# Two-layer trunk: state-space mixer, windowed attention, feed-forward blocks and norms

A Trainium2 kernel in raw Bass, and a series of changes to it. Each change is traced through the code, then its result is given.

The printed part is mainly the state-space mixer, which takes 64 groups in eight batches of four pairs. Pool builds the turn tables and read matrices, PE makes transposes, lag kernels, state additions and outputs in PSUM banks, DVE rotates and scans the states, and ACT evacuates banks, applies the GELU and rounds the results into `glu_high`. SP spreads the lag kernels through DRAM into `k_toep` and loads weights, while outputs pass through `y_dram` into `y_feat`. Buffers rotate over two or three slots by batch, and tensors of closed scopes share SBUF bytes with later ones. Order between engines comes from counted semaphores, each raised by an instruction that ends the work or comes after it.

## The inputs

The reference program's inputs, by name, type and shape:

~~~text
x: float32 [1, 512, 1024]
meta_tokens: float32 [16, 1024]
ln_mix: float32 [2, 1024]
ln_ffn: float32 [2, 1024]
ssm_lam_re: float32 [1, 64, 64]
ssm_lam_im: float32 [1, 64, 64]
ssm_log_dt: float32 [1, 64]
ssm_b_re: float32 [1, 64, 64, 16]
ssm_b_im: float32 [1, 64, 64, 16]
ssm_c_re: float32 [1, 64, 16, 64]
ssm_c_im: float32 [1, 64, 16, 64]
ssm_d: float32 [1, 1024]
ssm_w_glu_a: float32 [1, 1024, 1024]
ssm_w_glu_b: float32 [1, 1024, 1024]
attn_w_qkv: float32 [1, 1024, 1536]
attn_b_qkv: float32 [1, 1536]
attn_sinks: float32 [1, 16]
attn_w_o: float32 [1, 1024, 1024]
attn_b_o: float32 [1, 1024]
ffn_w_gate: float32 [2, 1024, 2816]
ffn_w_up: float32 [2, 1024, 2816]
ffn_w_down: float32 [2, 2816, 1024]
ln_f: float32 [1024]
~~~

## The kernel

This version passes the check below. Parts that the changes do not touch are left out, as marked.

~~~python
import math
from contextlib import ExitStack
import concourse.bass as bass
from concourse import mybir
F32 = mybir.dt.float32
F32R = mybir.dt.float32r
ALU = mybir.AluOpType
ACT = mybir.ActivationFunctionType
AX_X = mybir.AxisListType.X
P = 128
D = 1024
KB = D // P
SEQ, META = 512, 16
L = SEQ + META
HALF = L // 2
EPS = 1e-5
GROUPS, GROUP, STATE = 64, 16, 64
T = P // GROUP
C = L // T
CS = C - 1
PAIRS = GROUPS // 2
BATCHES = 8
TA = 8
PB = PAIRS // BATCHES
GB = 2 * PB
LOG2E = 1.0 / math.log(2.0)
ROUND = 1.5 * 2.0 ** 23
TWO_PI_HIGH = 6.28125
TWO_PI_LOW = 2 * math.pi - TWO_PI_HIGH
PI_BELOW = 3.1415925
LAM_NAMES = ("lam_bar_re", "lam_bar_im", "w_re", "w_im", "decay", "turn_re", "turn_im")
HEADS, KV_HEADS, HD = 16, 4, 64
CHUNK = 64
QB = 2 * CHUNK
BLOCKS = SEQ // QB
BAND = 2 * CHUNK
WIN = META + BAND
WINDOWS = SEQ // CHUNK - 1
HALVES = ((0, 0), (0, 1), (1, 0), (1, 1))
ROWS = 32
STEPS = KV_HEADS * BLOCKS
GLU_EARLY = 6
FIRST_QUERIES = 3
QUERY_STEPS = 2 * (KB - FIRST_QUERIES)
WO_STEPS = {QUERY_STEPS + i: (i % 2, 2 * (i // 2)) for i in range(STEPS - QUERY_STEPS)}
WO_EARLY = 2 * (len(WO_STEPS) // 2)
SCALE = 1.0 / math.sqrt(HD)
FF = -(-8 * D // (3 * 256)) * 256
FB = FF // P
DOWN_TILES = ((0, 6), (6, 6), (12, 5), (17, 5))
QUAD_GLU, N_GLU = 0, 4
QUAD_UP = (4, 28)
N_UP = FB // 2
QUAD_DOWN = (QUAD_UP[0] + N_UP, QUAD_UP[1] + N_UP)
N_DOWN = 4
QUAD_KV = QUAD_DOWN[0] + 2 * N_DOWN
QUAD_Q = QUAD_KV + 1
QUAD_WO = QUAD_Q + 2
assert QUAD_WO + 2 == QUAD_UP[1]
VEC = {"ln_ffn0": 0, "ln_mix1": 8, "ln_ffn1": 16, "ln_f": 24, "b_o": 32, "b_qkv": 40}
VECS = 52
STREAM_LINE, STREAM_SHIFT = 512, 256
FIRST = 256
def trunk(nc, x, meta_tokens, ln_mix, ln_ffn, lam_re, lam_im, log_dt, b_re, b_im, c_re, c_im,
          ssm_d, w_glu_a, w_glu_b, w_qkv, b_qkv, sinks, w_o, b_o, w_gate, w_up, w_down, ln_f, out):
    ctx = ExitStack()
    with ctx:
        def sb(name, shape, dt=F32, scope=ctx, align=32):
            return scope.enter_context(nc.sbuf_tensor(name, shape, dt, align_bytes=align))
        def streamed(name, shape, scope=ctx):
            sb(name + "_shift", [P, STREAM_SHIFT // 4], scope=scope, align=STREAM_LINE)
            return sb(name, shape, F32R, scope=scope)
        def sem(name):
            return ctx.enter_context(nc.semaphore(name))
# ... lines 75 to 91 left out
        banks = ctx.enter_context(nc.psum_tensor("banks", [P, 8, 512], F32))
        y_dram = nc.dram_tensor("y_dram", (BATCHES, T, GROUP, GB, C), F32, kind="Internal").ap()
        k_dram = nc.dram_tensor("k_dram", (BATCHES, PB, 2, GROUP, 2 * T - 1, GROUP), F32, kind="Internal").ap()
# ... lines 95 to 104 left out
        gain_diag = sb("gain_diag", [2 * GROUP, PAIRS, GROUP], scope=early)
        table_t = sb("table_t", [P, 2, PAIRS, TA // 2], scope=early)
        early.close()
        gate = sb("gate", [P, 2, L])
# ... lines 109 to 116 left out
        after_mixer = ExitStack()
        glu_high = streamed("glu_high", [P, KB, L], scope=after_mixer)
        glu_low = streamed("glu_low", [P, KB, L], scope=after_mixer)
        s5 = ExitStack()
        loaded = ExitStack()
        braw = {k: sb("raw_" + k, [PAIRS, 2 * STATE * GROUP], scope=loaded) for k in ("b_re", "b_im", "c_re", "c_im")}
        loaded.close()
        inj = sb("inj", [P, PB, 2, T, GROUP], scope=s5)
        inj_t = sb("inj_t", [P, PB, 2, T, GROUP], scope=s5)
        read = sb("read", [P, 3, 2, PB, T + 1, GROUP], scope=s5)
        read_t = sb("read_t", [P, PB, T, GROUP], scope=s5)
        k_lag = sb("k_lag", [P, 2, T, GROUP], scope=s5)
        k_toep = sb("k_toep", [P, 2, GB, P], scope=s5)
        turn = sb("turn", [P, 2, 2, PB, CS], scope=s5)
        turn_t = sb("turn_t", [P, 2, PB, TA, TA], scope=s5)
        decay_row = sb("decay_row", [P, 2, PB, CS], scope=s5)
        rows_only = ExitStack()
        u_row = sb("u_row", [C, 2, 16, T, GROUP], scope=rows_only)
        rows_only.close()
        zt = sb("zt", [P, 2, PB, CS], scope=s5)
        state = sb("state", [P, 2, 2, PB, CS], scope=s5)
        y_act = sb("y_act", [P, 2, GB, C], scope=s5)
        y_feat = sb("y_feat", [P, 2, T, C], scope=s5)
        inj_T = sb("inj_T", [P, PB, 2, P], scope=s5)
        u_state = sb("u_state", [P, GROUPS, C], scope=s5)
        nat = {k: sb("nat_" + k, [P, PAIRS, GROUP], scope=s5) for k in ("b_re", "b_im", "c_re", "neg_c_im")}
        bbar_pair = sb("bbar_pair", [P, 2, PAIRS, 2 * GROUP], scope=s5)
        lam_t = sb("lam_t", [P, len(LAM_NAMES), PAIRS], scope=s5)
        powr = sb("powr", [P, 2, T + 1, PAIRS], scope=s5)
        fine = sb("fine", [P, 2, PAIRS, TA + 1], scope=s5)
        coarse = sb("coarse", [P, 2, PAIRS, TA + 1], scope=s5)
        pow_t = sb("pow_t", [P, 2, 4, PAIRS], scope=s5)
        s5.close()
        after_mixer.close()
        att = ExitStack()
# ... lines 152 to 205 left out
        res_t, res_copied, u_normed, u_tr, u_copied = sem("res_t"), sem("res_copied"), sem("u_normed"), sem("u_tr"), sem("u_copied")
        coarse_ready, rows_cleared, side_ready, starts_ready = sem("coarse_ready"), sem("rows_cleared"), sem("side_ready"), sem("starts_ready")
        inj_ready, inj_tr, inj_copied = sem("inj_ready"), sem("inj_tr"), sem("inj_copied")
        turn_ready, read_ready = sem("turn_ready"), sem("read_ready")
        v_ready, k_ready, k_copied, zeros_made = sem("v_ready"), sem("k_ready"), sem("k_copied"), sem("zeros_made")
        d_ready, state_ready, y_ready, gelu_ready, y_placed, y_stored, bbar_placed = sem("d_ready"), sem("state_ready"), sem("y_ready"), sem("gelu_ready"), sem("y_placed"), sem("y_stored"), sem("bbar_placed")
        gt_rounded, gt_split, pairs_cleared = sem("gt_rounded"), sem("gt_split"), sem("pairs_cleared")
        fine_ready, powers_ready, k_stored, zeros_stored = sem("fine_ready"), sem("powers_ready"), sem("k_stored"), sem("zeros_stored")
        kv_scaled, kv_ready, pads_cleared, v_tr, v_rows_ready = sem("kv_scaled"), sem("kv_ready"), sem("pads_cleared"), sem("v_tr"), sem("v_rows_ready")
# ... lines 215 to 219 left out
        def power_view():
            return banks[:, 5, :].rearrange("p (r i t) -> p r i t", i=2, t=T)
        def state_banks():
            return banks[:, 2:4, 0:PB * CS]
        def parts_of(n):
            return [(0, FIRST, 512 - FIRST), (FIRST, L - FIRST, 0)] if n == L else [(META, SEQ, 0)]
        def bank_view(first, n):
            if n != L:
                return banks[:, first, 0:SEQ]
            return banks[:, first:first + 2, :].rearrange("p b c -> p (b c)")[:, 512 - FIRST:512 - FIRST + L]
        def tokens_of(ap, n):
            return ap if n == L else ap[:, META:L]
        def layer_rows(full, short, m, n):
            return rows(full, m, 0, L) if n == L else rows(short, m, 0, SEQ)
        def cols(ap, n):
            return ap.rearrange("p (h c) -> p h c", h=2) if n == L else ap[:, META:L]
        def norm_tiles(n):
            return (88, 6, 0) if n == L else (128, 4, META)
        def rows(ap, m, a=0, e=L):
            return ap[:, m, a:e] if isinstance(m, int) else ap[:, bass.ds(m, 1), a:e].rearrange("p o c -> p (o c)")
        def gain_of(name, m):
            return vecs[:, VEC[name] + m:VEC[name] + m + 1] if isinstance(m, int) else vecs[:, bass.ds(m + VEC[name], 1)]
        def rstd_banks(n):
            return banks[:, 6:8, 0:HALF] if n == L else banks[:, 7, :]
        def scores_of(s):
            b0 = 2 + 2 * (s % 2)
            return banks[:, b0:b0 + 2, 0:2 * WIN].rearrange("p h (c k) -> p h c k", c=2)
        def meta_of(s):
            b0 = 2 + 2 * (s % 2)
            return banks[0:2 * ROWS, b0:b0 + 2, 2 * WIN:2 * WIN + P]
        def heads_out(o, s):
            kv, b = s // BLOCKS, s % BLOCKS
            return o[:, 2 * kv:2 * kv + 2, b * QB:(b + 1) * QB].rearrange("p j (c q) -> p c j q", c=2)
        @block.sync
        def _(sp):
            def load_tile(quad, tile, src, rows=KB, wait=True):
                if wait:
                    sp.wait_ge(w_split, 4 * quad + 2 * tile - 2)
                sp.dma_start(raw[:, tile, 0:rows, :], src).then_inc(raw_loaded[tile], 16)
            def by_rows(w):
                return w.rearrange("(k p) n -> p k n", p=P)
            def place_lags(b):
                sp.wait_ge(k_copied, b + 1)
                sp.dma_start(k_dram[b, :, :, :, T - 1:, :].rearrange("r j q t c -> (r j q) (t c)"),
                             k_lag[:, b % 2].rearrange("p t c -> p (t c)")).then_inc(k_stored, 16)
                if b == 0:
                    sp.wait_ge(zeros_stored, 16)
                if b >= 2:
                    sp.wait_ge(y_ready, b - 1)
                sp.wait_ge(k_stored, 16 * (b + 1))
                for s in range(T):
                    sp.dma_start(
                        k_toep[(T - 1 - s) * GROUP:(T - s) * GROUP, b % 2],
                        k_dram[b, :, :, :, T - 1 - s:2 * T - 1 - s, :].rearrange("r j q t c -> q (r j) (t c)"),
                    ).then_inc(toep_placed, 16)
# ... lines 275 to 281 left out
            for i in range(4):
                if i == 2:
                    for n, (k, w) in enumerate((("c_re", c_re), ("c_im", c_im))):
                        for j in range(2):
                            sp.dma_start(braw[k][:].rearrange("r (q j n) -> r q j n", q=GROUP, j=2)[:, :, j, :],
# ... lines 287 to 300 left out
            for i in range(N_GLU):
                if i == 1:
                    sp.wait_ge(zeros_made, 1)
                    sp.dma_start(k_dram.rearrange("b r j q t c -> (b r j q) (t c)")[:, 0:(T - 1) * GROUP].rearrange("(p m) n -> p m n", p=P),
                                 k_toep[:, 0, 0:BATCHES, 0:(T - 1) * GROUP]).then_inc(zeros_stored, 16)
                    place_lags(0)
                    for b in range(BATCHES):
                        if b + 1 < BATCHES:
                            place_lags(b + 1)
                load_tile(i, 0, by_rows(w_glu_b[0])[:, :, 2 * P * i:2 * P * (i + 1)], wait=i > 0)
                if i == 1:
                    b = BATCHES - 1
                    sp.wait_ge(y_stored, 16 * BATCHES)
                    sp.wait_ge(gt_split, b - 1)
                    for g in range(GB // 2, GB):
                        sp.dma_start(y_feat[g * GROUP:(g + 1) * GROUP, b % 2],
                                     y_dram[b, :, :, g, :].rearrange("s q c -> q s c")).then_inc(y_placed, 16)
                load_tile(i, 1, by_rows(w_glu_a[0])[:, :, 2 * P * i:2 * P * (i + 1)], wait=i > 0)
            def load_ffn(layer):
                with sp.Fori(0, N_UP, 1) as i:
                    load_tile(QUAD_UP[layer] + i, 0, by_rows(w_gate[layer])[:, :, bass.ds(i * (2 * P), 2 * P)])
                    load_tile(QUAD_UP[layer] + i, 1, by_rows(w_up[layer])[:, :, bass.ds(i * (2 * P), 2 * P)])
                with sp.Fori(0, N_DOWN, 1) as i:
                    for t, (k0, nk) in enumerate(DOWN_TILES):
                        load_tile(QUAD_DOWN[layer] + 2 * i + t // 2, t % 2,
                                  by_rows(w_down[layer])[:, k0:k0 + nk, bass.ds(i * (2 * P), 2 * P)], rows=nk)
# ... lines 327 to 346 left out
        def _(pool):
            steps = [0]
            def step(ins):
                ins.then_inc(pool_step, 1)
                steps[0] += 1
                pool.wait_ge(pool_step, steps[0])
# ... lines 353 to 365 left out
            def cmul(dr, di, ar, ai, br, bi, t0, t1):
                nc.gpsimd.tensor_tensor(dr, ar, br, ALU.mult)
                nc.gpsimd.tensor_tensor(t0, ai, bi, ALU.mult)
                nc.gpsimd.tensor_tensor(di, ar, bi, ALU.mult)
                step(nc.gpsimd.tensor_tensor(t1, ai, br, ALU.mult))
                nc.gpsimd.tensor_tensor(dr, dr, t0, ALU.subtract)
                step(nc.gpsimd.tensor_tensor(di, di, t1, ALU.add))
            def turns(b):
                pr = slice(b * PB, (b + 1) * PB)
                if b >= 2:
                    pool.wait_ge(state_ready, b - 1)
                if b >= 1:
                    pool.wait_ge(turn_ready, b)
                shape = [P, PB, TA, TA]
                fr, fi = (fine[:, i, pr, 0:TA].unsqueeze(2).to_broadcast(shape) for i in range(2))
                gr, gi = (coarse[:, i, pr, 0:TA].unsqueeze(3).to_broadcast(shape) for i in range(2))
                tr, ti = (turn[:, b % 2, i, :, 0:TA * TA].rearrange("p r (a f) -> p r a f", f=TA) for i in range(2))
                nc.gpsimd.tensor_tensor(tr, gr, fr, ALU.mult)
                nc.gpsimd.tensor_tensor(turn_t[:, 0], gi, fi, ALU.mult)
                nc.gpsimd.tensor_tensor(ti, gr, fi, ALU.mult)
                step(nc.gpsimd.tensor_tensor(turn_t[:, 1], gi, fr, ALU.mult))
                nc.gpsimd.tensor_tensor(tr, tr, turn_t[:, 0], ALU.subtract)
                nc.gpsimd.tensor_tensor(ti, ti, turn_t[:, 1], ALU.add).then_inc(turn_ready, 1)
            def reads(b):
                pr = slice(b * PB, (b + 1) * PB)
                if b >= 3:
                    pool.wait_ge(y_ready, b - 2)
                rr, ri = read[:, b % 3, 0], read[:, b % 3, 1]
                cr = nat["c_re"][:, pr, :].unsqueeze(2)
                ci = nat["neg_c_im"][:, pr, :].unsqueeze(2)
                shape = [P, PB, T, GROUP]
                lr = powr[:, 0, 1:T + 1, pr].rearrange("p t r -> p r t").unsqueeze(3).to_broadcast(shape)
                li = powr[:, 1, 1:T + 1, pr].rearrange("p t r -> p r t").unsqueeze(3).to_broadcast(shape)
                crb, cib = cr.to_broadcast(shape), ci.to_broadcast(shape)
                nc.gpsimd.tensor_tensor(rr[:, :, 1:, :], crb, lr, ALU.mult)
                step(nc.gpsimd.tensor_tensor(read_t[:], cib, li, ALU.mult))
                nc.gpsimd.tensor_tensor(rr[:, :, 1:, :], rr[:, :, 1:, :], read_t[:], ALU.add)
                step(nc.gpsimd.tensor_tensor(ri[:, :, 1:, :], cib, lr, ALU.mult))
                step(nc.gpsimd.tensor_tensor(read_t[:], crb, li, ALU.mult))
                nc.gpsimd.tensor_tensor(ri[:, :, 1:, :], ri[:, :, 1:, :], read_t[:], ALU.subtract).then_inc(read_ready, 1)
            pool.wait_ge(nat_copied, 4)
            nc.gpsimd.memset(k_toep[:, 0], 0.0).then_inc(zeros_made, 1)
            pool.wait_ge(powers_ready, 1)
            reads(0)
            pool.wait_ge(fine_ready, 1)
            for tab, first in ((coarse, fine[:, :, :, TA]),):
                nc.gpsimd.memset(tab[:, 0, :, 0:1], 1.0)
                nc.gpsimd.memset(tab[:, 1, :, 0:1], 0.0)
                step(nc.gpsimd.tensor_copy(tab[:, :, :, 1], first))
                k = 1
                while k < TA:
                    shape = [P, PAIRS, k]
                    cmul(tab[:, 0, :, k + 1:2 * k + 1], tab[:, 1, :, k + 1:2 * k + 1], tab[:, 0, :, 1:k + 1], tab[:, 1, :, 1:k + 1],
                         tab[:, 0, :, k:k + 1].to_broadcast(shape), tab[:, 1, :, k:k + 1].to_broadcast(shape),
                         table_t[:, 0, :, 0:k], table_t[:, 1, :, 0:k])
                    k *= 2
            nc.gpsimd.memset(table_t[:, 0, 0:1, 0:1], 0.0).then_inc(coarse_ready, 1)
            pool.wait_ge(nat_ready, 1)
            turns(0)
            for b in range(1, BATCHES):
                turns(b)
                reads(b)
            def norm(index, n):
                tt, nt, _ = norm_tiles(n)
                pool.wait_ge(mean_taken, index + 1)
                nc.gpsimd.tensor_tensor(rstd[0:tt, 0:nt], mean_sq[0:tt, 0:nt], neg_half[0:tt, 0:nt],
                                        ALU.pow).then_inc(rstd_ready, 1)
            def feed_forward(layer, n, it0):
                a, e = (0, L) if n == L else (META, L)
                with pool.Fori(0, N_UP, 1) as i:
                    for j in range(2):
                        pool.wait_ge(gate_ready, 2 * i + (2 * it0 + j + 1))
                        nc.gpsimd.tensor_tensor(gate[:, j, a:e], gate[:, j, a:e], rstd_row[:, a:e], ALU.mult).then_inc(gate_scaled, 1)
# ... lines 439 to 447 left out
        def _(act):
            def round_weights(quad, off, wait=True):
                quad, off = quad + off // 4, off % 4
                slot, j = off // 2, off % 2
                act.wait_ge(raw_loaded[slot], 16 * (quad + 1))
                if wait:
                    act.wait_ge(w_used, 4 * quad + off - 1)
                nc.scalar.copy(w_high[:, j], raw[:, slot, :, j * P:(j + 1) * P]).then_inc(w_rounded, 1)
            act.wait_ge(angle_ready, 1)
            nc.scalar.activation(col["sin"][:], cols_in[:, 3], ACT.Sin)
# ... lines 458 to 465 left out
            for s in range(T):
                act.wait_ge(res_t, s + 1)
                b0 = 2 * (s % 2)
                nc.scalar.copy(res_v[:, :, :, s].rearrange("p (h k) c -> p h k c", h=2),
                               banks[:, b0:b0 + 2, 0:4 * C].rearrange("p h (k c) -> p h k c", k=4)).then_inc(res_copied, 1)
            act.wait_ge(rstd0, 1)
            for i in range(5):
                if i == 2:
                    act.wait_ge(nat_ready, 1)
                    act.wait_ge(pairs_cleared, 1)
                    for j in range(2):
                        for h, part in enumerate(("b_re", "b_im")):
                            ins = nc.scalar.copy(bbar_pair[j * STATE:(j + 1) * STATE, h, :, j * GROUP:(j + 1) * GROUP],
                                                 nat[part][j * STATE:(j + 1) * STATE])
                    ins.then_inc(bbar_placed, 1)
                if i < 4:
# ... lines 482 to 487 left out
                for h in range(2 * i - 2, 2 * i):
                    if i >= 1:
                        act.wait_ge(u_tr, h + 1)
                        b0 = 2 * (h % 2)
                        nc.scalar.copy(u_state[:, 8 * h:8 * h + 8, :].rearrange("p (h g) c -> p h (g c)", h=2),
                                       banks[:, b0:b0 + 2, 0:4 * C]).then_inc(u_copied, 1)
            act.wait_ge(vecs_t, 1)
            nc.scalar.copy(vecs[:], banks[:, 4, 0:VECS]).then_inc(vecs_ready, 1)
            act.wait_ge(vecs_ready, 1)
            nc.scalar.mul(q_bias[:], vecs[:, VEC["b_qkv"]:VEC["b_qkv"] + KB], SCALE)
            def front(b):
                act.wait_ge(inj_tr, b + 1)
                if b >= 1:
                    act.wait_ge(v_ready, b)
                nc.scalar.copy(inj_T[:].rearrange("p r i n -> p (r i n)").rearrange("p (h n) -> p h n", h=2),
                               banks[:, 0:2, :]).then_inc(inj_copied, 1)
            def side(b):
                pr = slice(b * PB, (b + 1) * PB)
                if b == 0:
                    act.wait_ge(coarse_ready, 1)
                    act.wait_ge(rows_cleared, 1)
                if b >= 2:
                    act.wait_ge(state_ready, b - 1)
                nc.scalar.copy(decay_row[:, b % 2, :, 1:], lam_t[:, 4, pr].unsqueeze(2).to_broadcast([P, PB, CS - 1]))
                nc.scalar.copy(turn[:, b % 2, :, :, TA * TA], coarse[:, :, pr, TA]).then_inc(side_ready, 1)
            def read_starts(b):
                pr = slice(b * PB, (b + 1) * PB)
                if b >= 3:
                    act.wait_ge(y_ready, b - 2)
                nc.scalar.copy(read[:, b % 3, 0, :, 0, :], nat["c_re"][:, pr, :])
                nc.scalar.copy(read[:, b % 3, 1, :, 0, :], nat["neg_c_im"][:, pr, :]).then_inc(starts_ready, 1)
            def lags(b):
                act.wait_ge(k_ready, b + 1)
                if b >= 2:
                    act.wait_ge(k_stored, 16 * (b - 1))
                nc.scalar.copy(k_lag[:, b % 2].rearrange("p t c -> p (t c)"), banks[:, 4, 0:P]).then_inc(k_copied, 1)
            def gelu(b):
                act.wait_ge(y_ready, b + 1)
                if b >= 2:
                    act.wait_ge(y_stored, 16 * (b - 1))
                nc.scalar.activation(y_act[:, b % 2].rearrange("p (r j) c -> p j r c", j=2),
                                     banks[:, 6:8, 0:4 * C].rearrange("p j (r c) -> p j r c", r=PB),
                                     ACT.Gelu_apprx_tanh).then_inc(gelu_ready, 1)
            def store_outputs(b):
                act.wait_ge(gelu_ready, b + 1)
                nc.scalar.dma_start(y_dram[b].rearrange("s q g c -> (s q) (g c)"),
                                    y_act[:, b % 2].rearrange("p g c -> p (g c)")).then_inc(y_stored, 16)
            def load_outputs(b):
                act.wait_ge(y_stored, 16 * (b + 1))
                if b >= 2:
                    act.wait_ge(gt_split, b - 1)
                for g in range(GB if b < BATCHES - 1 else GB // 2):
                    nc.scalar.dma_start(y_feat[g * GROUP:(g + 1) * GROUP, b % 2],
                                        y_dram[b, :, :, g, :].rearrange("s q c -> q s c")).then_inc(y_placed, 16)
            def round_input(b):
                act.wait_ge(y_placed, 16 * GB * (b + 1))
                nc.scalar.copy(glu_high[:, b], y_feat[:, b % 2].rearrange("p s c -> p (s c)")).then_inc(gt_rounded, 1)
            read_starts(0)
            read_starts(1)
            front(0)
            lags(0)
            side(0)
            for b in range(BATCHES):
                if b + 2 < BATCHES:
                    read_starts(b + 2)
                if b + 1 < BATCHES:
                    front(b + 1)
                    side(b + 1)
# ... lines 556 to 560 left out
                if b >= 1:
                    round_input(b - 1)
                if b == BATCHES - 2:
                    round_weights(QUAD_GLU, 0, wait=False)
                    round_weights(QUAD_GLU, 1, wait=False)
                gelu(b)
                store_outputs(b)
            load_outputs(BATCHES - 1)
            round_input(BATCHES - 1)
            def updated(k, m, n, gain):
                act.wait_ge(added, k + 1)
                act.wait_ge(sq_added, k)
                a, e = (0, L) if n == L else (META, L)
                if gain != "ln_f":
                    x_m = rows(x1_high, m, 0, SEQ) if gain == "ln_ffn1" else rows(x_high, m, a, e)
                    nc.scalar.mul(x_m, rows(residual, m, a, e), gain_of(gain, m)).then_inc(x_rounded, 1)
                nc.scalar.activation(square[:, a:e], rows(residual, m, a, e), ACT.Square).then_inc(squared, 1)
# ... lines 578 to 590 left out
            def spread_norm(index, n):
                act.wait_ge(rstd_spread, index + 1)
                nc.scalar.copy(cols(rstd_row[:], n), rstd_banks(n)).then_inc(rstd_copied, 1)
            def feed_forward(layer, n, it0, adds0, index, gain):
                a, e = (0, L) if n == L else (META, L)
                def up(i, first=False):
                    quad = QUAD_UP[layer] + i
                    for j in range(2):
# ... lines 599 to 603 left out
                    for j in range(2):
                        round_weights(quad, 4 + j)
                        act.wait_ge(up_taken, 2 * i + (2 * it0 + j + 1))
                        nc.scalar.copy(layer_rows(a_high, a1_high, 2 * i + j, n), prod[:, j, a:e]).then_inc(a_rounded, 1)
                def down(i, last):
                    quad = QUAD_DOWN[layer] + 2 * i
# ... lines 610 to 635 left out
            def query_block(i):
                kv, j = i // 2, i % 2
                act.wait_ge(q_scaled, i + 1)
                if kv >= 2:
                    act.wait_ge(scores_ready, (kv - 1) * BLOCKS)
                nc.scalar.activation(q_t[:, kv % 2, j, :], gate[:, j, 0:SEQ], ACT.Identity, scale=SCALE,
                                     bias=q_bias[:, i:i + 1]).then_inc(q_ready, 1)
# ... lines 643 to 650 left out
            def prob_transposed(s):
                act.wait_ge(prob_tr, s + 1)
                if s >= 2:
                    act.wait_ge(o_ready, s - 1)
                nc.scalar.copy(prob_tb[:, s % 2].rearrange("p i q -> p (i q)"), banks[:, 6, :])
                nc.scalar.copy(prob_tm[:, s % 2], meta_of(s)).then_inc(prob_t_ready, 1)
            def out_high(s):
                act.wait_ge(o_ready, s + 1)
                nc.scalar.copy(heads_out(o_high, s), banks[:, 7, 0:2 * P].rearrange("p (c j q) -> p c j q", c=2, j=2)).then_inc(o_rounded, 1)
            for i in range(2):
                round_weights(QUAD_Q, 2 + i)
# ... lines 662 to 691 left out
        def _(dve):
            steps = [0]
            def mark(ins):
                ins.then_inc(dve_step, 1)
                steps[0] += 1
            def step(ins):
                mark(ins)
                dve.wait_ge(dve_step, steps[0])
            def split_weights(quad, off):
                quad, off = quad + off // 4, off % 4
                slot, j = off // 2, off % 2
                dve.wait_ge(w_rounded, 4 * quad + (off + 1))
                nc.vector.tensor_tensor(w_low[:, j], raw[:, slot, :, j * P:(j + 1) * P], w_high[:, j],
                                        ALU.subtract).then_inc(w_split, 1)
            TT, TS, STT = nc.vector.tensor_tensor, nc.vector.tensor_scalar, nc.vector.scalar_tensor_tensor
# ... lines 707 to 736 left out
            def natural(i, k, sign):
                dve.wait_ge(nat_tr, i + 1)
                TS(nat[k][:].rearrange("p r q -> p q r"),
                   banks[:, 4 + i % 2, 0:GROUP * PAIRS].rearrange("p (q r) -> p q r", q=GROUP), sign, None, ALU.mult).then_inc(nat_copied, 1)
# ... lines 741 to 775 left out
            def cmul(dr, di, ar, ai, br, bi, t0, t1):
                TT(dr, ar, br, ALU.mult)
                TT(t0, ai, bi, ALU.mult)
                TT(di, ar, bi, ALU.mult)
                step(TT(t1, ai, br, ALU.mult))
                TT(dr, dr, t0, ALU.subtract)
                step(TT(di, di, t1, ALU.add))
# ... lines 783 to 801 left out
            k = 1
            while k < TA:
                s = [P, PAIRS, k]
                cmul(fine[:, 0, :, k + 1:2 * k + 1], fine[:, 1, :, k + 1:2 * k + 1], fine[:, 0, :, 1:k + 1], fine[:, 1, :, 1:k + 1],
# ... lines 806 to 810 left out
            dve.wait_ge(gain_loaded, 32)
            TT(nat["b_re"][:], nat["b_re"][:], gain_nat[:], ALU.mult)
            step(TT(nat["b_im"][:], nat["b_im"][:], gain_nat[:], ALU.mult))
            wr = lam_t[:, 2].unsqueeze(2).to_broadcast([P, PAIRS, GROUP])
            wi = lam_t[:, 3].unsqueeze(2).to_broadcast([P, PAIRS, GROUP])
            nat_t = turn_t[:].rearrange("p i r a f -> p (i r a f)").rearrange("p (r q) -> p r q", q=GROUP)
            step(TT(nat_t, nat["b_re"][:], wi, ALU.mult))
            TT(nat["b_re"][:], nat["b_re"][:], wr, ALU.mult)
            sc = inj_t[:].rearrange("p r i s q -> p (r i s q)")[:, 0:PAIRS * GROUP].rearrange("p (r q) -> p r q", q=GROUP)
            step(TT(sc, nat["b_im"][:], wi, ALU.mult))
            step(TT(nat["b_re"][:], nat["b_re"][:], sc, ALU.subtract))
            step(TT(nat["b_im"][:], nat["b_im"][:], wr, ALU.mult))
            TT(nat["b_im"][:], nat["b_im"][:], nat_t, ALU.add).then_inc(nat_ready, 1)
            dve.wait_ge(nat_ready, 1)
            def make_injection(b):
                pr = slice(b * PB, (b + 1) * PB)
                both = [P, PB, 2 * T, GROUP]
                powers = power_view()[:, pr]
                b_re = nat["b_re"][:, pr, :].unsqueeze(2)
                b_im = nat["b_im"][:, pr, :].unsqueeze(2)
                if b >= 1:
                    dve.wait_ge(inj_tr, b)
# ... lines 833 to 846 left out
            nc.vector.memset(decay_row[:], 0.0).then_inc(rows_cleared, 1)
            flat = lambda ap: ap.rearrange("p r c -> p (r c)")
            def split_input(b):
                dve.wait_ge(gt_rounded, b + 1)
                TT(glu_low[:, b], y_feat[:, b % 2].rearrange("p s c -> p (s c)"), glu_high[:, b], ALU.subtract).then_inc(gt_split, 1)
            make_injection(1)
            for b in range(BATCHES):
                pr = slice(b * PB, (b + 1) * PB)
                tr, ti = (flat(turn[:, b % 2, i]).unsqueeze(1).to_broadcast([P, 2, PB * CS]) for i in range(2))
                v, cross, out = state_banks(), zt[:].rearrange("p i r c -> p i (r c)"), state[:, b % 2].rearrange("p i r c -> p i (r c)")
                dve.wait_ge(turn_ready, b + 1)
                dve.wait_ge(side_ready, b + 1)
                dve.wait_ge(v_ready, b + 1)
                TT(cross, v, ti, ALU.mult)
                step(TT(v, v, tr, ALU.mult))
                TT(v[:, 0], v[:, 0], cross[:, 1], ALU.add)
                step(TT(v[:, 1], v[:, 1], cross[:, 0], ALU.subtract))
                for i in range(2):
                    ins = nc.vector.tensor_tensor_scan(v[:, i], flat(decay_row[:, b % 2]), v[:, i], 0.0, ALU.mult, ALU.add)
                step(ins)
                TT(cross, v, ti, ALU.mult)
                step(TT(v, v, tr, ALU.mult))
                if b >= 2:
                    dve.wait_ge(y_ready, b - 1)
                TT(out[:, 0], v[:, 0], cross[:, 1], ALU.subtract)
                TT(out[:, 1], v[:, 1], cross[:, 0], ALU.add).then_inc(state_ready, 1)
                if b + 2 < BATCHES:
                    make_injection(b + 2)
                if b >= 2:
                    split_input(b - 2)
                if b == BATCHES - 2:
                    dve.wait_ge(k_ready, BATCHES)
                    split_weights(QUAD_GLU, 0)
                    split_weights(QUAD_GLU, 1)
            split_input(BATCHES - 2)
            split_input(BATCHES - 1)
            step(nc.vector.memset(sq_sum[:], 0.0))
            def updated(k, m, n, gain):
# ... lines 885 to 921 left out
            def feed_forward(layer, n, it0, adds0, index, gain):
                a, e = (0, L) if n == L else (META, L)
                def up(i, first=False):
                    quad = QUAD_UP[layer] + i
                    for j in range(2):
# ... lines 927 to 974 left out
            def query_block(i):
                dve.wait_ge(w_used, 4 * QUAD_Q + i + 1)
                if i < 2:
                    dve.wait_ge(kv_ready, 2)
                else:
                    dve.wait_ge(q_ready, i - 1)
                TT(gate[:, i % 2, 0:SEQ], banks[:, i % 2, :], rstd_row[:, META:], ALU.mult).then_inc(q_scaled, 1)
# ... lines 982 to 1008 left out
            def out_low(s):
                dve.wait_ge(o_rounded, s + 1)
                TT(heads_out(o_low, s), banks[:, 7, 0:2 * P].rearrange("p (c j q) -> p c j q", c=2, j=2),
                   heads_out(o_high, s), ALU.subtract).then_inc(o_split, 1)
# ... lines 1013 to 1040 left out
        def _(pe):
            def product(quad, off, first_k, nk, xh, xl, bank, n, start=True, stop=True, each=None, w_k=0, used=True):
                quad, off = quad + off // 4, off % 4
                j = off % 2
                pe.wait_ge(w_split, 4 * quad + (off + 1))
                parts = parts_of(n)
                for k in range(w_k, w_k + nk):
                    if each:
                        each(k)
                    for w, xx in ((w_high, xh), (w_high, xl), (w_low, xh)):
                        for h, (c0, cn, b0) in enumerate(parts):
                            last_one = k == w_k + nk - 1 and w is w_low
                            base = -META if xx.shape[2] == SEQ else 0
                            ins = nc.tensor.matmul(banks[:, bank + h, b0:b0 + cn], w[:, j, k, :],
                                                   xx[:, first_k + k, c0 + base:c0 + base + cn],
                                                   start=start and k == 0 and w is w_high and xx is xh,
                                                   stop=stop and last_one)
                if used:
                    ins.then_inc(w_used, 1)
# ... lines 1060 to 1099 left out
            def injection(b):
                pe.wait_ge(inj_ready, b + 1)
                if b == 0:
                    pe.wait_ge(u_copied, 8)
                if b >= 1:
                    pe.wait_ge(inj_copied, b)
                for r_ in range(PB):
                    for i in range(2):
                        n = 2 * r_ + i
                        ins = nc.tensor.transpose(banks[:, n // 4, (n % 4) * P:(n % 4 + 1) * P],
                                                  inj[:, r_, i].rearrange("p s q -> p (s q)"), ident[:])
                ins.then_inc(inj_tr, 1)
            def additions(b):
                pe.wait_ge(inj_copied, b + 1)
                pe.wait_ge(u_copied, b + 1)
                if b >= 1:
                    pe.wait_ge(state_ready, b)
                for r_ in range(PB):
                    for j in range(2):
                        for i in range(2):
                            ins = nc.tensor.matmul(banks[j * STATE:(j + 1) * STATE, 2 + i, r_ * CS:(r_ + 1) * CS],
                                                   inj_T[:, r_, i, j * STATE:(j + 1) * STATE],
                                                   u_state[:, b * GB + 2 * r_ + j, 0:CS], start=True, stop=True)
                ins.then_inc(v_ready, 1)
            def lags(b):
                pe.wait_ge(read_ready, b + 1)
                if b == 0:
                    pe.wait_ge(d_ready, 1)
                    pe.wait_ge(bbar_placed, 1)
                    pe.wait_ge(vecs_ready, 1)
                pe.wait_ge(starts_ready, b + 1)
                if b >= 1:
                    pe.wait_ge(k_copied, b)
                def lag_rows(r_):
                    return banks[r_ * 2 * GROUP:(r_ + 1) * 2 * GROUP, 4, 0:P]
                for i in range(2):
                    for r_ in range(PB):
                        ins = nc.tensor.matmul(lag_rows(r_), bbar_pair[:, i, b * PB + r_, :],
                                               read[:, b % 3, i, r_, 0:T].rearrange("p t q -> p (t q)"),
                                               start=i == 0, stop=i == 1)
                    if i == 0:
                        for r_ in range(PB):
                            nc.tensor.matmul(lag_rows(r_)[:, 0:GROUP], ident[0:2 * GROUP, 0:2 * GROUP], d_diag[:, b * PB + r_, :],
                                             start=False, stop=False)
                ins.then_inc(k_ready, 1)
            def outputs(b):
                pe.wait_ge(toep_placed, 16 * T * (b + 1))
                pe.wait_ge(state_ready, b + 1)
                if b >= 1:
                    pe.wait_ge(gelu_ready, b)
                for r_ in range(PB):
                    c0 = r_ * C
                    for j in range(2):
                        nc.tensor.matmul(banks[:, 6 + j, c0:c0 + C], k_toep[:, b % 2, 2 * r_ + j, :],
                                         u_state[:, b * GB + 2 * r_ + j, :], start=True, stop=False)
                    for i in range(2):
                        for j in range(2):
                            hs = slice(j * STATE, (j + 1) * STATE)
                            ins = nc.tensor.matmul(banks[:, 6 + j, c0 + 1:c0 + C],
                                                   read[hs, b % 3, i, r_, 1:T + 1].rearrange("p t q -> p (t q)"),
                                                   state[hs, b % 2, i, r_, :], start=False, stop=i == 1)
                ins.then_inc(y_ready, 1)
            def early_glu(off):
                product(QUAD_GLU, off, 0, GLU_EARLY, glu_high, glu_low, 2 * off, L, stop=False, used=False,
                        each=lambda k: pe.wait_ge(gt_split, k + 1))
            injection(0)
            lags(0)
            additions(0)
            for b in range(BATCHES):
                if b + 1 < BATCHES:
                    injection(b + 1)
                    lags(b + 1)
                    additions(b + 1)
                outputs(b)
            early_glu(0)
            pe.wait_ge(state_ready, BATCHES)
            early_glu(1)
            for k in range(GLU_EARLY, KB):
                pe.wait_ge(gt_split, k + 1)
                for off in range(2):
                    product(QUAD_GLU, off, 0, 1, glu_high, glu_low, 2 * off, L, start=False, stop=k == KB - 1,
                            w_k=k, used=k == KB - 1)
            for i in range(N_GLU):
                for off in range(4):
# ... lines 1184 to 1187 left out
                    elif off == 3:
                        pe.wait_ge(gelu_ready, BATCHES)
                    product(QUAD_GLU + i, off, 0, KB, glu_high, glu_low, 2 * off, L)
            def mean(index, n):
                tt, nt, c0 = norm_tiles(n)
                pe.wait_ge(sq_added, KB * (index + 1))
                for t in range(nt):
                    ins = nc.tensor.matmul(banks[0:tt, 3 if index == 3 else 7, t:t + 1], sq_sum[:, c0 + t * tt:c0 + (t + 1) * tt], ones[:, 0:1],
                                           start=True, stop=True)
                ins.then_inc(mean_summed, 1)
            def spread(index, n):
                tt, nt, _ = norm_tiles(n)
                pe.wait_ge(diag_ready, index + 1)
                for t in range(nt):
                    o = rstd_banks(n)[:, t // 3, (t % 3) * tt:(t % 3 + 1) * tt] if n == L else rstd_banks(n)[:, t * tt:(t + 1) * tt]
                    ins = nc.tensor.matmul(o, ones[0:tt, :], diag[0:tt, t * tt:(t + 1) * tt], start=True, stop=True)
                ins.then_inc(rstd_spread, 1)
# ... lines 1205 to 1351 left out
_INS = ["x", "meta_tokens", "ln_mix", "ln_ffn", "ssm_lam_re", "ssm_lam_im", "ssm_log_dt", "ssm_b_re", "ssm_b_im",
        "ssm_c_re", "ssm_c_im", "ssm_d", "ssm_w_glu_a", "ssm_w_glu_b", "attn_w_qkv", "attn_b_qkv", "attn_sinks",
        "attn_w_o", "attn_b_o", "ffn_w_gate", "ffn_w_up", "ffn_w_down", "ln_f"]
def kernel(**inputs):
# ... lines 1356 to 1361 left out
    for name in _INS:
        a = _np.ascontiguousarray(inputs[name])
        arrays[f"in_{name}"] = a
        args.append(nc.dram_tensor(f"in_{name}", a.shape, _mybir.dt.from_np(a.dtype), kind="ExternalInput").ap())
    args.append(nc.dram_tensor("out", (1, SEQ, D), F32, kind="ExternalOutput").ap())
# ... lines 1367 to 1370 left out
~~~

## The check

Each version is built for the chip and then run in the instruction-level simulator with its race detector on. The run must end, and the outputs must be finite and agree with the reference within bounds. A version can fail by a data race (a PSUM bank conflict among them), a semaphore race, a deadlock, NaN or inf, wrong values, a read of memory that it has not written, or a refusal by the build. The simulator fills memory that was never written with NaN and refuses most reads of bytes that still belong to an earlier tile.

## Change 1, to the kernel above

~~~diff
--- before.py
+++ after.py
@@ -123,6 +123,7 @@
         loaded.close()
         inj = sb("inj", [P, PB, 2, T, GROUP], scope=s5)
         inj_t = sb("inj_t", [P, PB, 2, T, GROUP], scope=s5)
+        inj_T = sb("inj_T", [P, PB, 2, P], scope=s5)
         read = sb("read", [P, 3, 2, PB, T + 1, GROUP], scope=s5)
         read_t = sb("read_t", [P, PB, T, GROUP], scope=s5)
         k_lag = sb("k_lag", [P, 2, T, GROUP], scope=s5)
@@ -134,10 +135,9 @@
         u_row = sb("u_row", [C, 2, 16, T, GROUP], scope=rows_only)
         rows_only.close()
         zt = sb("zt", [P, 2, PB, CS], scope=s5)
-        state = sb("state", [P, 2, 2, PB, CS], scope=s5)
+        state = sb("state", [P, 2, PB, CS], scope=s5)
         y_act = sb("y_act", [P, 2, GB, C], scope=s5)
         y_feat = sb("y_feat", [P, 2, T, C], scope=s5)
-        inj_T = sb("inj_T", [P, PB, 2, P], scope=s5)
         u_state = sb("u_state", [P, GROUPS, C], scope=s5)
         nat = {k: sb("nat_" + k, [P, PAIRS, GROUP], scope=s5) for k in ("b_re", "b_im", "c_re", "neg_c_im")}
         bbar_pair = sb("bbar_pair", [P, 2, PAIRS, 2 * GROUP], scope=s5)
@@ -308,13 +308,6 @@
                         if b + 1 < BATCHES:
                             place_lags(b + 1)
                 load_tile(i, 0, by_rows(w_glu_b[0])[:, :, 2 * P * i:2 * P * (i + 1)], wait=i > 0)
-                if i == 1:
-                    b = BATCHES - 1
-                    sp.wait_ge(y_stored, 16 * BATCHES)
-                    sp.wait_ge(gt_split, b - 1)
-                    for g in range(GB // 2, GB):
-                        sp.dma_start(y_feat[g * GROUP:(g + 1) * GROUP, b % 2],
-                                     y_dram[b, :, :, g, :].rearrange("s q c -> q s c")).then_inc(y_placed, 16)
                 load_tile(i, 1, by_rows(w_glu_a[0])[:, :, 2 * P * i:2 * P * (i + 1)], wait=i > 0)
             def load_ffn(layer):
                 with sp.Fori(0, N_UP, 1) as i:
@@ -536,7 +529,7 @@
                 act.wait_ge(y_stored, 16 * (b + 1))
                 if b >= 2:
                     act.wait_ge(gt_split, b - 1)
-                for g in range(GB if b < BATCHES - 1 else GB // 2):
+                for g in range(GB):
                     nc.scalar.dma_start(y_feat[g * GROUP:(g + 1) * GROUP, b % 2],
                                         y_dram[b, :, :, g, :].rearrange("s q c -> q s c")).then_inc(y_placed, 16)
             def round_input(b):
@@ -853,7 +846,7 @@
             for b in range(BATCHES):
                 pr = slice(b * PB, (b + 1) * PB)
                 tr, ti = (flat(turn[:, b % 2, i]).unsqueeze(1).to_broadcast([P, 2, PB * CS]) for i in range(2))
-                v, cross, out = state_banks(), zt[:].rearrange("p i r c -> p i (r c)"), state[:, b % 2].rearrange("p i r c -> p i (r c)")
+                v, cross, out = state_banks(), zt[:].rearrange("p i r c -> p i (r c)"), state[:].rearrange("p i r c -> p i (r c)")
                 dve.wait_ge(turn_ready, b + 1)
                 dve.wait_ge(side_ready, b + 1)
                 dve.wait_ge(v_ready, b + 1)
@@ -866,8 +859,8 @@
                 step(ins)
                 TT(cross, v, ti, ALU.mult)
                 step(TT(v, v, tr, ALU.mult))
-                if b >= 2:
-                    dve.wait_ge(y_ready, b - 1)
+                if b >= 1:
+                    dve.wait_ge(y_ready, b)
                 TT(out[:, 0], v[:, 0], cross[:, 1], ALU.subtract)
                 TT(out[:, 1], v[:, 1], cross[:, 0], ALU.add).then_inc(state_ready, 1)
                 if b + 2 < BATCHES:
@@ -1157,7 +1150,7 @@
                             hs = slice(j * STATE, (j + 1) * STATE)
                             ins = nc.tensor.matmul(banks[:, 6 + j, c0 + 1:c0 + C],
                                                    read[hs, b % 3, i, r_, 1:T + 1].rearrange("p t q -> p (t q)"),
-                                                   state[hs, b % 2, i, r_, :], start=False, stop=i == 1)
+                                                   state[hs, i, r_, :], start=False, stop=i == 1)
                 ins.then_inc(y_ready, 1)
             def early_glu(off):
                 product(QUAD_GLU, off, 0, GLU_EARLY, glu_high, glu_low, 2 * off, L, stop=False, used=False,
@@ -1170,8 +1163,9 @@
                     injection(b + 1)
                     lags(b + 1)
                     additions(b + 1)
+                else:
+                    early_glu(0)
                 outputs(b)
-            early_glu(0)
             pe.wait_ge(state_ready, BATCHES)
             early_glu(1)
             for k in range(GLU_EARLY, KB):
~~~

The change allocates `inj_T` right after `inj_t`, keeps one `state` buffer instead of two, issues all of the last batch's `y_feat` loads from ACT, and runs `early_glu(0)` before the last `outputs`. Two things are to be checked: whether `u_state` at its new address shares no bytes with `u_row` while both are live, and whether `early_glu(0)` waits on nothing that needs `outputs(BATCHES - 1)`.

The tensors after `rows_only.close()` are laid from the start of `u_row`, which takes 2 * 16 * 8 * 16 floats, 16384 bytes a partition. Ahead of `u_state` now stand `zt` (2080 bytes), `state` (2080), `y_act` and `y_feat` (4224 each), so `u_state` begins at byte 12608. `u_row` holds only 32 of the 64 groups, so it is still in use when trip 1 starts copying into `u_state`.

The copy for h = 0 fills bytes 12608 to 14720, in the second half of `u_row`. Its wait, `act.wait_ge(u_tr, h + 1)`, speaks only of groups 0 to 7, from the first half. Queue order on ACT does not help: the Trainium skill's "ScalarE: Activation LUTs" says back-to-back ACTIVATEs overlap. The copy is unordered against the write that fills the second half, a data race.

`early_glu(0)` waits for `w_split` at 1 and `gt_split` at 6. `split_input(5)` gives the sixth in DVE's trip 7, behind `y_ready` at 7 from `outputs(6)`. This place holds.

Verdict: it fails with a data race.

Result: the version failed with a data race.

~~~text
RaceCondition: Single-core race (core 0)
WRITE(u_state) without proper synchronization with prior op WRITE(u_row) which is Activation instruction #27, but this WRITE is only synchronized with Activation instructions through #26.
Prior Instruction I-655 : ACT Activation out=[dt.float32@u_row_set+2160:[[4096, 66], [128, 16], [1, 16]]] in=[dt.float32@xt_set+256:[[8192, 66], [1, 256]], 0, dt.float32@rstd_set:[[8, 66], [1, 1]], 0] func=ActivationFunctionType.Identity 
Current Instruction I-664 : ACT TensorCopy wait:S[u_tr]>=1 out=[dt.float32@u_state_set:[[4224, 128], [1, 528]]] in=[dt.float32@banks_set:[[4096, 128], [512, 2], [1, 264]]]  update:S[u_copied]++1
~~~

## Change 2, to the kernel above

~~~diff
--- before.py
+++ after.py
@@ -134,7 +134,7 @@
         u_row = sb("u_row", [C, 2, 16, T, GROUP], scope=rows_only)
         rows_only.close()
         zt = sb("zt", [P, 2, PB, CS], scope=s5)
-        state = sb("state", [P, 2, 2, PB, CS], scope=s5)
+        state = sb("state", [P, 2, PB, CS], scope=s5)
         y_act = sb("y_act", [P, 2, GB, C], scope=s5)
         y_feat = sb("y_feat", [P, 2, T, C], scope=s5)
         inj_T = sb("inj_T", [P, PB, 2, P], scope=s5)
@@ -308,13 +308,6 @@
                         if b + 1 < BATCHES:
                             place_lags(b + 1)
                 load_tile(i, 0, by_rows(w_glu_b[0])[:, :, 2 * P * i:2 * P * (i + 1)], wait=i > 0)
-                if i == 1:
-                    b = BATCHES - 1
-                    sp.wait_ge(y_stored, 16 * BATCHES)
-                    sp.wait_ge(gt_split, b - 1)
-                    for g in range(GB // 2, GB):
-                        sp.dma_start(y_feat[g * GROUP:(g + 1) * GROUP, b % 2],
-                                     y_dram[b, :, :, g, :].rearrange("s q c -> q s c")).then_inc(y_placed, 16)
                 load_tile(i, 1, by_rows(w_glu_a[0])[:, :, 2 * P * i:2 * P * (i + 1)], wait=i > 0)
             def load_ffn(layer):
                 with sp.Fori(0, N_UP, 1) as i:
@@ -397,6 +390,8 @@
                 lr = powr[:, 0, 1:T + 1, pr].rearrange("p t r -> p r t").unsqueeze(3).to_broadcast(shape)
                 li = powr[:, 1, 1:T + 1, pr].rearrange("p t r -> p r t").unsqueeze(3).to_broadcast(shape)
                 crb, cib = cr.to_broadcast(shape), ci.to_broadcast(shape)
+                nc.gpsimd.tensor_copy(rr[:, :, 0, :], nat["c_re"][:, pr, :])
+                nc.gpsimd.tensor_copy(ri[:, :, 0, :], nat["neg_c_im"][:, pr, :])
                 nc.gpsimd.tensor_tensor(rr[:, :, 1:, :], crb, lr, ALU.mult)
                 step(nc.gpsimd.tensor_tensor(read_t[:], cib, li, ALU.mult))
                 nc.gpsimd.tensor_tensor(rr[:, :, 1:, :], rr[:, :, 1:, :], read_t[:], ALU.add)
@@ -419,7 +414,6 @@
                          tab[:, 0, :, k:k + 1].to_broadcast(shape), tab[:, 1, :, k:k + 1].to_broadcast(shape),
                          table_t[:, 0, :, 0:k], table_t[:, 1, :, 0:k])
                     k *= 2
-            nc.gpsimd.memset(table_t[:, 0, 0:1, 0:1], 0.0).then_inc(coarse_ready, 1)
             pool.wait_ge(nat_ready, 1)
             turns(0)
             for b in range(1, BATCHES):
@@ -536,7 +530,7 @@
                 act.wait_ge(y_stored, 16 * (b + 1))
                 if b >= 2:
                     act.wait_ge(gt_split, b - 1)
-                for g in range(GB if b < BATCHES - 1 else GB // 2):
+                for g in range(GB):
                     nc.scalar.dma_start(y_feat[g * GROUP:(g + 1) * GROUP, b % 2],
                                         y_dram[b, :, :, g, :].rearrange("s q c -> q s c")).then_inc(y_placed, 16)
             def round_input(b):
@@ -853,7 +847,7 @@
             for b in range(BATCHES):
                 pr = slice(b * PB, (b + 1) * PB)
                 tr, ti = (flat(turn[:, b % 2, i]).unsqueeze(1).to_broadcast([P, 2, PB * CS]) for i in range(2))
-                v, cross, out = state_banks(), zt[:].rearrange("p i r c -> p i (r c)"), state[:, b % 2].rearrange("p i r c -> p i (r c)")
+                v, cross, out = state_banks(), zt[:].rearrange("p i r c -> p i (r c)"), state[:].rearrange("p i r c -> p i (r c)")
                 dve.wait_ge(turn_ready, b + 1)
                 dve.wait_ge(side_ready, b + 1)
                 dve.wait_ge(v_ready, b + 1)
@@ -866,8 +860,8 @@
                 step(ins)
                 TT(cross, v, ti, ALU.mult)
                 step(TT(v, v, tr, ALU.mult))
-                if b >= 2:
-                    dve.wait_ge(y_ready, b - 1)
+                if b >= 1:
+                    dve.wait_ge(y_ready, b)
                 TT(out[:, 0], v[:, 0], cross[:, 1], ALU.subtract)
                 TT(out[:, 1], v[:, 1], cross[:, 0], ALU.add).then_inc(state_ready, 1)
                 if b + 2 < BATCHES:
@@ -1157,7 +1151,7 @@
                             hs = slice(j * STATE, (j + 1) * STATE)
                             ins = nc.tensor.matmul(banks[:, 6 + j, c0 + 1:c0 + C],
                                                    read[hs, b % 3, i, r_, 1:T + 1].rearrange("p t q -> p (t q)"),
-                                                   state[hs, b % 2, i, r_, :], start=False, stop=i == 1)
+                                                   state[hs, i, r_, :], start=False, stop=i == 1)
                 ins.then_inc(y_ready, 1)
             def early_glu(off):
                 product(QUAD_GLU, off, 0, GLU_EARLY, glu_high, glu_low, 2 * off, L, stop=False, used=False,
@@ -1170,8 +1164,9 @@
                     injection(b + 1)
                     lags(b + 1)
                     additions(b + 1)
+                else:
+                    early_glu(0)
                 outputs(b)
-            early_glu(0)
             pe.wait_ge(state_ready, BATCHES)
             early_glu(1)
             for k in range(GLU_EARLY, KB):
~~~

The change keeps one `state` buffer, moves the last `y_feat` loads to ACT and `early_glu(0)` before the last `outputs`, adds Pool copies into `read`'s row 0, and drops the `memset` that increments `coarse_ready`. Two things are to be checked: whether row 0 of `read` has its writes ordered against each other and its readers, and whether ACT's wait on `coarse_ready` in `side(0)` can be met.

`reads(0)` on Pool now writes row 0 of `read[:, 0]` with two copies from `nat`, behind `pool.wait_ge(powers_ready, 1)`. ACT's `read_starts(0)` still writes the same bytes, and its only wait, `act.wait_ge(y_ready, b - 2)`, begins at batch 3. After the copies `reads(0)` raises `pool_step`, which Pool itself awaits, and `read_ready`, which PE's `lags` awaits. PE's `lags(0)` also awaits `starts_ready` at 1, so it follows `read_starts(0)`. `reads` has no wait on `starts_ready`.

The two writes are unordered in both directions, a data race. Both engines store the same values and PE awaits both semaphores, so on a chip these bytes would still be right; here the simulator's rule is what breaks.

`side(0)` has `act.wait_ge(coarse_ready, 1)`, and the removed `memset` carried the increment it awaited. ACT would stop there, `side_ready` would stay at 0, and DVE's trip 0 would stand on it, a deadlock. ACT issues `read_starts(0)` before `side(0)`, so the race is met first.

Verdict: it fails with a data race.

Result: the version failed with a data race.

~~~text
RaceCondition: Single-core race (core 0)
WRITE(read) without proper synchronization with prior op WRITE(read) which is Pool instruction #16, but this WRITE is only synchronized with Pool instructions through #14.
Prior Instruction I-385 :  PL TensorCopy wait:S[powers_ready]>=1 out=[dt.float32@read_set:[[3456, 128], [144, 4], [1, 16]]] in=[dt.float32@nat_c_re_set:[[512, 128], [1, 64]]] 
Current Instruction I-722 : ACT TensorCopy out=[dt.float32@read_set:[[3456, 128], [144, 4], [1, 16]]] in=[dt.float32@nat_c_re_set:[[512, 128], [1, 64]]] 
~~~

## Change 3, to the kernel above

~~~diff
--- before.py
+++ after.py
@@ -134,7 +134,7 @@
         u_row = sb("u_row", [C, 2, 16, T, GROUP], scope=rows_only)
         rows_only.close()
         zt = sb("zt", [P, 2, PB, CS], scope=s5)
-        state = sb("state", [P, 2, 2, PB, CS], scope=s5)
+        state = sb("state", [P, 2, PB, CS], scope=s5)
         y_act = sb("y_act", [P, 2, GB, C], scope=s5)
         y_feat = sb("y_feat", [P, 2, T, C], scope=s5)
         inj_T = sb("inj_T", [P, PB, 2, P], scope=s5)
@@ -308,13 +308,6 @@
                         if b + 1 < BATCHES:
                             place_lags(b + 1)
                 load_tile(i, 0, by_rows(w_glu_b[0])[:, :, 2 * P * i:2 * P * (i + 1)], wait=i > 0)
-                if i == 1:
-                    b = BATCHES - 1
-                    sp.wait_ge(y_stored, 16 * BATCHES)
-                    sp.wait_ge(gt_split, b - 1)
-                    for g in range(GB // 2, GB):
-                        sp.dma_start(y_feat[g * GROUP:(g + 1) * GROUP, b % 2],
-                                     y_dram[b, :, :, g, :].rearrange("s q c -> q s c")).then_inc(y_placed, 16)
                 load_tile(i, 1, by_rows(w_glu_a[0])[:, :, 2 * P * i:2 * P * (i + 1)], wait=i > 0)
             def load_ffn(layer):
                 with sp.Fori(0, N_UP, 1) as i:
@@ -536,7 +529,7 @@
                 act.wait_ge(y_stored, 16 * (b + 1))
                 if b >= 2:
                     act.wait_ge(gt_split, b - 1)
-                for g in range(GB if b < BATCHES - 1 else GB // 2):
+                for g in range(GB):
                     nc.scalar.dma_start(y_feat[g * GROUP:(g + 1) * GROUP, b % 2],
                                         y_dram[b, :, :, g, :].rearrange("s q c -> q s c")).then_inc(y_placed, 16)
             def round_input(b):
@@ -853,7 +846,7 @@
             for b in range(BATCHES):
                 pr = slice(b * PB, (b + 1) * PB)
                 tr, ti = (flat(turn[:, b % 2, i]).unsqueeze(1).to_broadcast([P, 2, PB * CS]) for i in range(2))
-                v, cross, out = state_banks(), zt[:].rearrange("p i r c -> p i (r c)"), state[:, b % 2].rearrange("p i r c -> p i (r c)")
+                v, cross, out = state_banks(), zt[:].rearrange("p i r c -> p i (r c)"), state[:].rearrange("p i r c -> p i (r c)")
                 dve.wait_ge(turn_ready, b + 1)
                 dve.wait_ge(side_ready, b + 1)
                 dve.wait_ge(v_ready, b + 1)
@@ -866,8 +859,8 @@
                 step(ins)
                 TT(cross, v, ti, ALU.mult)
                 step(TT(v, v, tr, ALU.mult))
-                if b >= 2:
-                    dve.wait_ge(y_ready, b - 1)
+                if b >= 1:
+                    dve.wait_ge(y_ready, b)
                 TT(out[:, 0], v[:, 0], cross[:, 1], ALU.subtract)
                 TT(out[:, 1], v[:, 1], cross[:, 0], ALU.add).then_inc(state_ready, 1)
                 if b + 2 < BATCHES:
@@ -1157,7 +1150,7 @@
                             hs = slice(j * STATE, (j + 1) * STATE)
                             ins = nc.tensor.matmul(banks[:, 6 + j, c0 + 1:c0 + C],
                                                    read[hs, b % 3, i, r_, 1:T + 1].rearrange("p t q -> p (t q)"),
-                                                   state[hs, b % 2, i, r_, :], start=False, stop=i == 1)
+                                                   state[hs, i, r_, :], start=False, stop=i == 1)
                 ins.then_inc(y_ready, 1)
             def early_glu(off):
                 product(QUAD_GLU, off, 0, GLU_EARLY, glu_high, glu_low, 2 * off, L, stop=False, used=False,
@@ -1170,8 +1163,9 @@
                     injection(b + 1)
                     lags(b + 1)
                     additions(b + 1)
+                else:
+                    early_glu(0)
                 outputs(b)
-            early_glu(0)
             pe.wait_ge(state_ready, BATCHES)
             early_glu(1)
             for k in range(GLU_EARLY, KB):
~~~

The change keeps one `state` buffer instead of two, issues all of the last batch's `y_feat` loads from ACT, and runs `early_glu(0)` before the last `outputs`. Two things are to be checked: whether each write of `state` follows the `outputs` that read the previous batch, with no cycle of waits between DVE and PE, and whether the smaller `state` leaves `u_state` clear of `u_row`'s bytes.

From b = 1 on, DVE's trip b writes `state` behind `dve.wait_ge(y_ready, b)`. The b-th increment rides on the last matmul of `outputs(b - 1)`, and the Trainium skill's "TensorE: Matmul & The Clock Gate" has MATMULs complete in program order, so the previous batch has been read. For b of 1 and up, that trip needs `additions(b)` and `outputs(b - 1)`, both in PE's trip b - 1, while PE's trip b needs `state_ready` at b + 1. The engines alternate and no circle forms. In the last trip `early_glu(0)` needs `w_split` at 1, from DVE's trip 6, and `gt_split` at 6, from `split_input(5)` in trip 7, which stands behind `outputs(6)`.

`u_row` takes 16384 bytes a partition, and the tensors after `rows_only.close()` start where it starts. `zt`, `state`, `y_act`, `y_feat` and `inj_T` take 2080 + 2080 + 4224 + 4224 + 4096 = 16704 bytes, so `u_state` begins 320 bytes past `u_row`. `inj_T` overlaps its tail, but `front(0)` awaits `inj_tr`, and `injection(0)` awaited `u_copied` at 8.

Verdict: it passes the check.

Result: the version passed the check.
